# A change to a kernel

A Trainium2 kernel in Tile for eight cores. Each change is traced through the code before it is run; then its result is given, and at the end why.

## The inputs

From the reference program:

~~~python
D_MODEL = 1024
BATCH = 1
SEQ = 512
DEPTH = 2
GRID_W = 64
CTX_LEN = 256
EPS = 1e-6
DA_HEADS = 4
DA_HEAD_DIM = 64
DA_V_DIM = 2 * DA_HEAD_DIM
DA_WIDTH = DA_HEADS * 2 * DA_HEAD_DIM
ROPE_AXIS_DIM = DA_HEAD_DIM // 2
ROPE_THETA = 10000.0
Q_BLOCK = 128
CM_CHUNK = 128
CM_GROUPS = 4
CM_WIDTH = 512
CM_GROUP_W = CM_WIDTH // CM_GROUPS
FN_GROUPS = 4
FN_WIDTH = 512
FN_GROUP_W = FN_WIDTH // FN_GROUPS
N_BRANCH = 3
BRANCH_W = 512
SPLIT_POINTS = [DA_WIDTH, 2 * DA_WIDTH, 3 * DA_WIDTH, 3 * DA_WIDTH + CM_WIDTH,
                3 * DA_WIDTH + 2 * CM_WIDTH, 3 * DA_WIDTH + 2 * CM_WIDTH + FN_WIDTH]
IN_COLS = SPLIT_POINTS[-1] + N_BRANCH * D_MODEL
PEER_HEADS = 8
PEER_KEYS = 128
PEER_EXPERTS = PEER_KEYS * PEER_KEYS
PEER_QDIM = 256
PEER_HALF = PEER_QDIM // 2
PEER_TOPK = 16
PEER_TOKEN_BLOCK = 128
kernel_name = 'hybrid_diffattn_chunkmlp_fourier_peer_dit'
F32 = jnp.float32
_drawn_inputs = setup_float32
def setup_float32(seed: int = 0) -> dict:
    key = jax.random.key(0)
    ks = jax.random.split(key, 23)
    def nrm(k, shape, scale):
        return jax.random.normal(k, shape, F32) * scale
    D = D_MODEL
    return {
        'x': nrm(ks[0], (BATCH, SEQ, D), 1.0),
        'c': nrm(ks[1], (BATCH, D), 1.0),
        'ctx': nrm(ks[2], (BATCH, CTX_LEN, D), 1.0),
        'c_ctx': nrm(ks[3], (D,), 1.0),
        'w_ada': nrm(ks[4], (DEPTH, D, 6 * D), 0.5 * D ** -0.5),
        'b_ada': nrm(ks[5], (DEPTH, 6 * D), 0.02),
        'norm1_g': 1.0 + nrm(ks[6], (DEPTH, D), 0.02),
        'norm2_g': 1.0 + nrm(ks[7], (DEPTH, D), 0.02),
        'w_in': nrm(ks[8], (DEPTH, D, IN_COLS), D ** -0.5),
        'b_gate': nrm(ks[9], (DEPTH, N_BRANCH * D), 0.02),
        'q_norm_g': 1.0 + nrm(ks[10], (DEPTH, DA_HEAD_DIM), 0.02),
        'k_norm_g': 1.0 + nrm(ks[11], (DEPTH, DA_HEAD_DIM), 0.02),
        'lam_params': nrm(ks[12], (DEPTH, 4, DA_HEAD_DIM), 0.1),
        'subln_g': 1.0 + nrm(ks[13], (DEPTH, DA_V_DIM), 0.02),
        'cm_ln_g': 1.0 + nrm(ks[14], (DEPTH, CM_WIDTH), 0.02),
        'cm_w_s': nrm(ks[15], (DEPTH, CM_GROUPS, CM_CHUNK, CM_CHUNK), CM_CHUNK ** -0.5),
        'cm_b_s': 1.0 + nrm(ks[16], (DEPTH, CM_GROUPS, CM_CHUNK), 0.02),
        'w_branch': nrm(ks[17], (DEPTH, N_BRANCH, BRANCH_W, D), BRANCH_W ** -0.5),
        'w_out': nrm(ks[18], (DEPTH, D, D), D ** -0.5),
        'peer_w_q': nrm(ks[19], (DEPTH, D, PEER_HEADS * PEER_QDIM), D ** -0.5),
        'peer_sub_keys': nrm(ks[20], (DEPTH, PEER_HEADS, 2, PEER_KEYS, PEER_HALF), PEER_HALF ** -0.5),
        'peer_u': nrm(ks[21], (DEPTH, PEER_EXPERTS, D), D ** -0.5),
        'peer_v': nrm(ks[22], (DEPTH, PEER_EXPERTS, D), PEER_HEADS ** -0.5),
    }
def setup_float32(seed=0):
    import zlib
    import numpy as np
    out = dict(_drawn_inputs(seed))
    spreads = {}
    factors = {'norm1_g': 5.229,
     'norm2_g': 29.254,
     'b_gate': 8.0,
     'q_norm_g': 8.0,
     'k_norm_g': 8.0,
     'lam_params': 7.072,
     'subln_g': 64.0,
     'cm_ln_g': 8.0,
     'cm_b_s': 8.0}
    for name, (base, spread) in spreads.items():
        noise = np.random.default_rng([zlib.crc32(name.encode()), seed]).standard_normal(out[name].shape)
        drawn = base * np.exp(spread * noise) if base else spread * noise
        out[name] = jnp.asarray(drawn.astype(out[name].dtype))
    for name, factor in factors.items():
        out[name] = (out[name] * factor).astype(out[name].dtype)
    return out
def setup_inputs():
    return {k: jnp.asarray(v).astype(jnp.bfloat16) for k, v in setup_float32(0).items()}
~~~

## The kernel

This version passes the check below. Parts that the changes do not touch are left out, as marked.

~~~python
import math
import numpy as np
import concourse.bass as bass
import concourse.tile as tile
from concourse import mybir
from concourse.kernels.custom_comms.mesh import (
    tile_mesh_allgather_device,
    tile_mesh_alltoall_device,
)
F32 = mybir.dt.float32
F16 = mybir.dt.float16
BF = mybir.dt.bfloat16
# ... lines 13 to 19 left out
GROUPS = [list(range(8))]
# ... lines 21 to 34 left out
def _tables():
# ... lines 36 to 51 left out
    for nm, n in (("dftx", 512), ("dftc", 256)):
# ... lines 53 to 55 left out
        t[nm] = np.stack([hi, lo], 2).reshape(n // 128, 128, 4 * n)
    c, s = dft(128)
    t["dftg"] = np.stack([np.concatenate([c[h * 64:h * 64 + 64], -s[h * 64:h * 64 + 64]], 0) for h in range(2)], 1).reshape(128, 256)
    return {k: np.ascontiguousarray(v, dtype=np.float16 if k in ("dftx", "dftc", "iota") else np.float32) for k, v in t.items()}
def kernel(tc, ins, outs):
    _body(tc, ins, outs[0])
def _body(tc, ins, out, dbg=None):
    nc = tc.nc
    V, A, P, T, S = nc.vector, nc.scalar, nc.gpsimd, nc.tensor, nc.sync
    tabs = {k: nc.inline_tensor(v, name="tab_" + k) for k, v in _tables().items()}
    I = {k: v[tuple(slice(None) for _ in v.shape)] for k, v in ins.items()}
    TB = {k: v[tuple(slice(None) for _ in v.shape)] for k, v in tabs.items()}
    O = out[tuple(slice(None) for _ in out.shape)]
    pid = S.partition_id()
    def dump(name, ap):
        if dbg is not None and name in dbg:
            d = dbg[name]
            S.dma_start(d[tuple(slice(None) for _ in d.shape)], ap)
# ... lines 74 to 78 left out
    with contextlib.ExitStack() as st:
# ... lines 80 to 82 left out
        dp = st.enter_context(tc.tile_pool(name="dr", bufs=1, space=bass.MemoryType.DRAM))
# ... lines 84 to 92 left out
        def rstd_of(ss, dim, npart, w, pool, nm):
            t_ = pool.tile([128, w], F32, name=nm + "_m", tag=nm + "_m")
            r_ = pool.tile([128, w], F32, name=nm + "_r", tag=nm + "_r")
            h_ = pool.tile([128, w], F32, name=nm + "_h", tag=nm + "_h")
            q_ = pool.tile([128, w], F32, name=nm + "_q", tag=nm + "_q")
# ... lines 98 to 102 left out
            for _ in range(3):
# ... lines 104 to 107 left out
        def rstd_pool(ss, dim, r0, r1, w, pool, nm):
            t_ = pool.tile([128, w], F32, name=nm + "_m", tag=nm + "_m")
            r_ = pool.tile([128, w], F32, name=nm + "_r", tag=nm + "_r")
# ... lines 111 to 113 left out
        def norm_rows(pool, r0, r1, nm):
            xs = pool.tile([96, 1024], F32, name="xs", tag=nm + "xs")
            s2 = pool.tile([96, 2], F32, name="s2", tag=nm + "s2")
# ... lines 117 to 120 left out
            r_ = rstd_pool(s2[r0:r1, 0:1], 1024, r0, r1, 1, pool, nm)
# ... lines 122 to 124 left out
        def rows_T(xs, r0, r1):
            nr = r1 - r0
            pvs = []
            for g0 in (0, 4):
# ... lines 129 to 132 left out
                pvs.append(pv)
            return pvs
        def modulate_rows(pool, l, r0, r1, pvs, aff, j, nm):
            nr = r1 - r0
            h32 = pool.tile([128, 8, nr], F32, name="h32", tag=nm + "h32")
# ... lines 138 to 151 left out
        def send_pair(pool, hv, dst, nm):
            hl = pool.tile([128, 2, 8, 32], F16, name="hl", tag=nm + "hl", bufs=2)
# ... lines 154 to 156 left out
        def send_rows(pool, l, r0, r1, xs, aff, j, dst, nm, mid=None):
            pvs = rows_T(xs, r0, r1)
            if mid is not None:
                mid()
            h32 = modulate_rows(pool, l, r0, r1, pvs, aff, j, nm)
            for i, p in enumerate(range(r0 // 32, r1 // 32)):
                if p == 2 and r0 < 64:
                    modulate_ctx(l, h32, pvs, aff, j)
                send_pair(pool, h32[:, :, i * 32:i * 32 + 32], dst[p], nm)
        halls = {}
        def pieces(key, npair):
            if key not in halls:
                hx = wp.tile([128, 3, 4096], F16, name="hx", tag="hx")
                halls[key] = [hx[:, p].rearrange("p (r z k c) -> p r z k c", r=8, z=2, k=8) for p in range(npair)]
            return halls[key]
# ... lines 172 to 183 left out
        gate = dp.tile([1, 16], F16, name="gate")
# ... lines 185 to 204 left out
        ident = const("ident", [128, 128], F32, TB["ident"])
# ... lines 206 to 209 left out
        iota32 = ap.tile([128, 128], F16, name="iota32")
        S.dma_start(iota32[:], TB["iota"])
        cosT = const("cosT", [128, 512], F32, TB["cos"])
        sinT = const("sinT", [128, 512], F32, TB["sin"])
# ... lines 214 to 216 left out
        chl = ap.tile([128, 8, 2, 2], F16, name="chl")
# ... lines 218 to 227 left out
            md = ap.tile([128, 6, 2], F32, name="md", tag="md", bufs=2)
            V.tensor_add(md[:], mt[:], pmv[:, :, 1, :])
            V.tensor_tensor(md[:], md[:], ba[:, l].unsqueeze(2).to_broadcast([128, 6, 2]), OP.add)
            ag(modT[:, l].rearrange("p (r f) -> p r f", r=8), md[:].rearrange("p t v -> p (t v)"), "R p f -> S p R f")
        def mod_scr(l):
            pt = ps()
            T.transpose(pt[:96, :128], modT[:, l, :], ident[:])
            ms = ap.tile([96, 128], F32, name="ms", tag="ms", bufs=1)
            A.copy(ms[:], pt[:96, :128])
            S.dma_start(scr[l][:], ms[:])
        A1, A2 = {}, {}
        def mod_aff(l, js=(1, 4)):
            for j in js:
                d_, g_ = (A1, g1b) if j == 1 else (A2, g2b)
                d_[l] = const(f"A{j}_{l}", [128, 8, 2])
                V.tensor_scalar(d_[l][:], modv[:, l, j], 1.0, None, OP.add)
                V.tensor_tensor(d_[l][:], d_[l][:], g_[:, l].unsqueeze(2).to_broadcast([128, 8, 2]), OP.mult)
        mhalf = const("mhalf", [128, 16], F32)
        V.memset(mhalf[:], -0.5)
        identh = const("identh", [128, 128], F16)
        identb = const("identb", [128, 128], BF)
        iotar = const("iotar", [128, 128, 16], F16)
        selm = const("selm", [128, 176], F16)
        self_ = const("self_", [128, 16], F32)
        ones = const("ones", [128, 1], F32)
        ecst = const("ecst", [128, 16], F32)
        def late_consts():
            V.tensor_copy(identh[:], ident[:])
            V.tensor_copy(identb[:], ident[:])
            V.memset(ones[:], 1.0)
            V.memset(ecst[:], math.e)
            V.tensor_copy(iotar[:], iota32[:].unsqueeze(2).to_broadcast([128, 128, 16]))
            V.memset(selm[:], 0.0)
            V.tensor_reduce(self_[:], ident[:].rearrange("p (r a) -> p a r", a=16), AX.X, OP.add)
            V.tensor_copy(selm[:, 80:96], self_[:])
        modv = modT[:].rearrange("p l (j k v) -> p l j k v", j=6, v=2)
        def mod_rows(l, j):
            t_ = wp.tile([96, 1024], F32, name="mrow", tag="mrow", bufs=1)
            src = scr[l][:].rearrange("(j k v) p -> j v k p", j=6, v=2)
            for v, lo, hi in ((0, 0, 64), (1, 64, 96)):
                s_ = src[j, v].unsqueeze(0)
                S.dma_start(t_[lo:hi, :].rearrange("q (k p) -> q k p", k=8), s_.to_broadcast([hi - lo, 8, 128]))
            return t_
        def transpose_rows(src, nrow, nk, dst_cb):
            for g0 in range(0, nk, 4):
                pt = ps()
                v = pt[:].rearrange("p (g c) -> p g c", g=4)
                gn = min(4, nk - g0)
                for g in range(gn):
                    T.transpose(v[:, g, :nrow], src(g0 + g), ident[:nrow, :nrow])
                dst_cb(g0, gn, v[:, :gn, :nrow])
        ov = O.rearrange("b (n r a) d -> (b n) a r d", r=8, a=16)
        for l in range(2):
            last = l == 1
            li = 0.8 - 0.6 * math.exp(-0.3 * l)
            nt = 4 if last else 6
            no = nt * 16
            man = contextlib.ExitStack()
            man.enter_context(tc.manual_schedule(engines=ALL))
            with tc.tile_pool(name="ph1", bufs=1) as p1:
                qk = p1.tile([128, 6, 2, 64], F32, name="qk")
                vhl = p1.tile([128, 6, 2, 128], F16, name="vhl")
                zuv = p1.tile([128, 6, 128], F32, name="zuv")
                zfz = p1.tile([128, 6, 2, 2, 128], F16, name="zfz")
                bgb = p1.tile([128, 3], BF, name="bgb")
                bg = p1.tile([128, 3], F32, name="bg")
                wsb = p1.tile([128, 128], BF, name="wsb")
                wsT = p1.tile([128, 128], BF, name="wsT")
                bsb = p1.tile([128, 1], BF, name="bsb")
                bs = p1.tile([128, 1], F32, name="bs")
                lng_b = p1.tile([128, 64], BF, name="lng_b")
                qkgb = p1.tile([128, 128], BF, name="qkgb")
                qkg = p1.tile([128, 2, 64], F32, name="qkg")
                lpb = p1.tile([128, 256], BF, name="lpb")
                sgb = p1.tile([128, 128], BF, name="sgb")
                subg = p1.tile([128, 128], F32, name="subg")
                nlam = p1.tile([128, 1], F32, name="nlam")
                sq = p1.tile([128, 6, 2, 64], F32, name="sq")
                hl16 = p1.tile([128, 6, 5, 64], F16, name="hl16")
# ... lines 307 to 313 stand in the diff
                        S.dma_start(t_, src.unsqueeze(0).to_broadcast([128, src.shape[0]]))
                    bl(qkgb[:, 0:64], I["q_norm_g"][l])
                    bl(qkgb[:, 64:128], I["k_norm_g"][l])
                    S.dma_start(lng_b[:], I["cm_ln_g"][l:l + 1, bass.ds(pid * 64, 64)].to_broadcast([128, 64]))
                    S.dma_start(bgb[:], I["b_gate"][l].rearrange("(n c d) -> c d n", n=3, d=128)[bass.ds(pid, 1)].rearrange("c d n -> (c d) n"))
                    S.dma_start(bsb[:], I["cm_b_s"][l].rearrange("g p -> p g"))
# ... lines 320 to 335 stand in the diff
                    V.tensor_copy(bg[:], bgb[:])
                    V.tensor_copy(bs[:], bsb[:])
                    pw = ps(BF)
                    T.transpose(pw[:, :128], wsb[:], identb[:])
                    A.copy(wsT[:], pw[:, :128])
                    lpv = lpb[:].rearrange("p (a b d) -> p a b d", a=2, b=2)
                    lpp = p1.tile([128, 2, 64], F32, name="lpp")
                    V.tensor_mul(lpp[:], lpv[:, :, 0], lpv[:, :, 1])
                    lps = p1.tile([128, 2], F32, name="lps")
                    V.tensor_reduce(lps[:], lpp[:], AX.X, OP.add)
                    lpe = p1.tile([128, 2], F32, name="lpe")
                    A.activation(lpe[:], lps[:], AF.Exp)
                    V.tensor_sub(nlam[:], lpe[:, 1:2], lpe[:, 0:1])
                    V.tensor_scalar(nlam[:], nlam[:], -li, None, OP.add)
                    V.tensor_scalar(subg[:], sgb[:], 1.0 - li, None, OP.mult)
                ys = p1.tile([128, 8, no], F32, name="ys")
# ... lines 352 to 363 stand in the diff
                    A.copy(ys[:, :, n0 * 16:(n0 + nn) * 16].rearrange("p r (n a) -> p n r a", a=16),
                           py[:, :L_].rearrange("p (n r a) -> p n r a", r=8, a=16))
                rqs = {}
                def prep_a(n0, n1):
                    m = n1 - n0
                    V.tensor_mul(sq[:, n0:n1], qk[:, n0:n1], qk[:, n0:n1])
                    qs = p1.tile([128, 2 * m], F32, name="qs", tag="qs", bufs=2)
                    V.tensor_reduce(qs[:], sq[:, n0:n1].rearrange("p n a d -> p (n a) d"), AX.X, OP.add)
                    rqs[n0] = rstd_pool(qs[:], 64, 0, 128, 2 * m, p1, f"qk{n0}")
                def prep_b(n0, n1):
                    m = n1 - n0
                    rq = rqs[n0]
                    V.tensor_tensor(qk[:, n0:n1], qk[:, n0:n1], rq[:].rearrange("p (n a) -> p n a", a=2).unsqueeze(3).to_broadcast([128, m, 2, 64]), OP.mult)
                    V.tensor_tensor(qk[:, n0:n1].rearrange("p n a d -> p n (a d)"), qk[:, n0:n1].rearrange("p n a d -> p n (a d)"), qkg[:].rearrange("p a d -> p (a d)").unsqueeze(1).to_broadcast([128, m, 128]), OP.mult)
                    if n0 < 4:
                        x1 = min(n1, 4)
                        qx = qk[:, n0:x1].rearrange("p n a d -> p (n a d)")
                        sx = sq[:, n0:x1].rearrange("p n a d -> p (n a d)")
                        qv = qx.rearrange("p (g h i) -> p g h i", h=2, i=16)
                        sv = sx.rearrange("p (g h i) -> p g h i", h=2, i=16)
                        snv = sinT[:, n0 * 128:x1 * 128].rearrange("p (g h i) -> p g h i", h=2, i=16)
                        V.tensor_mul(sv[:, :, 0], qv[:, :, 1], snv[:, :, 0])
                        V.tensor_mul(sv[:, :, 1], qv[:, :, 0], snv[:, :, 1])
                        V.tensor_mul(qx, qx, cosT[:, n0 * 128:x1 * 128])
                        V.tensor_add(qx, qx, sx)
                    A.copy(hl16[:, n0:n1, 0:4:2], qk[:, n0:n1])
                    A.copy(hl16[:, n0:n1, 3], qk[:, n0:n1, 1])
                    V.tensor_sub(hl16[:, n0:n1, 1:5:3], qk[:, n0:n1], hl16[:, n0:n1, 0:4:2])
                with tc.tile_pool(name="ph1h", bufs=1) as ph, tc.tile_pool(name="ph1x", bufs=1) as p2:
                    hp = ph.tile([128, 6, 2, 8, 8, 16], F16, name="hp")
                    hall = pieces(l, 3)
                    if l == 0:
                        A.copy(xo[:], xr)
                        mod_mm(0)
                        xs = norm_rows(p2, 0, 96, "n1")
                        send_rows(p2, 0, 0, 96, xs, A1, 0, hall, "n1", lambda: mod_aff(0, (1,)))
# ... lines 400 to 412 stand in the diff
                        V.tensor_copy(hp[:, n].rearrange("p z k r a -> p r (z k) a"), hall[n // 2][:, :, :, :, m * 16:m * 16 + 16].rearrange("p r z k a -> p r (z k) a"))
                    def chunk_a(n):
                        full = n < nt
                        c0, c1 = (0, 448) if full else (64, 256)
                        pa = ps()
                        for k in range(8):
                            for z in range(2):
                                T.matmul(pa[:, c0:c1], hp[:, n, z, k].rearrange("p r a -> p (r a)"), wi[:, k, c0:c1], start=k == 0 and z == 0, stop=k == 7 and z == 1)
                        if full:
                            A.copy(qk[:, n], pa[:, 0:128].rearrange("p (a d) -> p a d", a=2))
                            A.activation(zuv[:, n], pa[:, 256:384], AF.Gelu)
                            V.tensor_copy(zfz[:, n, 0, 0, 0:64], pa[:, 384:448])
                            V.tensor_sub(zfz[:, n, 1, 0, 0:64], pa[:, 384:448], zfz[:, n, 0, 0, 0:64])
                            V.tensor_copy(zfz[:, n, :, 1, 64:128], zfz[:, n, :, 0, 0:64])
                        else:
                            A.copy(qk[:, n, 1], pa[:, 64:128])
                        A.copy(vhl[:, n, 0], pa[:, 128:256])
                        V.tensor_sub(vhl[:, n, 1], pa[:, 128:256], vhl[:, n, 0])
                    if last:
                        V.memset(qk[:, 4:6, 0], 1.0)
                    P.memset(zfz[:, :, :, 0, 64:128], 0.0)
                    P.memset(zfz[:, :, :, 1, 0:64], 0.0)
                    relay(0)
                    relay(1)
                    if l == 0:
                        small_compute()
                    for n in range(4):
                        chunk_a(n)
                        if l == 1 and n == 0:
                            small_compute()
                        if n + 2 < 4 or l == 0:
                            relay(n + 2)
# ... lines 445 to 454 stand in the diff
                    fft("dftx", 0, 4)
                    prep_b(0, 4)
                    if l == 0:
                        mod_scr(0)
                        mod_scr(1)
                    if l == 1:
                        relay(4)
                        relay(5)
                    chunk_a(4)
                    chunk_a(5)
                with tc.tile_pool(name="ph1b", bufs=1) as p2:
                    wb = nonlocal_wb[0]
                    def qkT(n0, n1):
                        m = n1 - n0
                        pt, pl = psg(F16), psg(F16)
                        for i in range(m):
                            T.transpose(pt[:, i * 128:i * 128 + 128], hl16[:, n0 + i, 0:2].rearrange("p z d -> p (z d)"), identh[:])
                            T.transpose(pt[:, (m + i) * 128:(m + i) * 128 + 128], hl16[:, n0 + i, 2:4].rearrange("p z d -> p (z d)"), identh[:])
                            T.transpose(pl[:64, i * 128:i * 128 + 128], hl16[:, n0 + i, 4], identh[:])
                        A.copy(qst[:, n0 * 128:n1 * 128], pt[:, :m * 128])
                        V.tensor_copy(kst[:, n0 * 128:n1 * 128], pt[:, m * 128:2 * m * 128])
                        A.copy(klo[:, n0 * 128:n1 * 128], pl[:64, :m * 128])
                    prep_a(4, 6)
                    zu, zv = zuv[:, :, 0:64], zuv[:, :, 64:128]
                    st_ = p2.tile([128, 2, 6], F32, name="st_")
                    V.memset(st_[:], 0.0)
                    sqz = p2.tile([128, 6, 64], F32, name="sqz")
                    V.tensor_reduce(st_[:, 0, :nt], zv[:, :nt], AX.X, OP.add)
                    V.tensor_mul(sqz[:, :nt], zv[:, :nt], zv[:, :nt])
                    V.tensor_reduce(st_[:, 1, :nt], sqz[:, :nt], AX.X, OP.add)
                    stg = p2.tile([128, 8, 12], F32, name="stg")
                    ag(stg[:], st_[:].rearrange("p a n -> p (a n)"), "R p f -> S p R f")
                    prep_b(4, 6)
                    if not last:
                        fft("dftc", 4, 2)
                    yrv = p2.tile([128, 8, no], F32, name="yrv")
                    a2a(yrv[:], ys[:], "R p S f -> S p R f")
                    qkT(0, 4)
                    msnd = p2.tile([128, nt, 64], F32, name="msnd")
                    mrcv = p2.tile([128, 8, 64], F32, name="mrcv")
                    def chunk_mix():
                        sts = p2.tile([128, 2, 6], F32, name="sts")
                        V.tensor_reduce(sts[:].rearrange("p a n -> p (a n)"), stg[:].rearrange("p r f -> p f r"), AX.X, OP.add)
                        mu = p2.tile([128, 6], F32, name="mu")
                        V.tensor_scalar(mu[:], sts[:, 0], 1.0 / 512, None, OP.mult)
                        mu2 = p2.tile([128, 6], F32, name="mu2")
                        V.tensor_mul(mu2[:], mu[:], mu[:])
                        var = p2.tile([128, 6], F32, name="var")
                        V.scalar_tensor_tensor(var[:], sts[:, 1], 1.0 / 512, mu2[:], OP.mult, OP.subtract)
                        V.tensor_scalar(var[:], var[:], 0.0, None, OP.max)
                        rv = rstd_of(var[:], 1.0, 128, 6, p2, "ln")
                        vn = sqz
                        V.tensor_tensor(vn[:, :nt], zv[:, :nt], mu[:, :nt].unsqueeze(2).to_broadcast([128, nt, 64]), OP.subtract)
                        V.tensor_tensor(vn[:, :nt], vn[:, :nt], rv[:, :nt].unsqueeze(2).to_broadcast([128, nt, 64]), OP.mult)
                        V.tensor_tensor(vn[:, :nt], vn[:, :nt], lng_b[:].unsqueeze(1).to_broadcast([128, nt, 64]), OP.mult)
                        vnh = p2.tile([128, 2, nt, 64], F16, name="vnh")
                        A.copy(vnh[:, 0], vn[:, :nt])
                        V.tensor_sub(vnh[:, 1], vn[:, :nt], vnh[:, 0])
                        return vnh
                    def chunk_mm(vnh):
                        pc = psg()
                        for z in range(2):
                            T.matmul(pc[:, :nt * 64], wsT[:], vnh[:, z].rearrange("p n c -> p (n c)"), start=z == 0, stop=z == 1)
                        V.scalar_tensor_tensor(msnd[:], pc[:, :nt * 64].rearrange("p (n c) -> p n c", c=64), bs[:, 0:1], zu[:, :nt], OP.add, OP.mult)
                        a2a(mrcv[:no], msnd[:], "R (S a) n f -> S (n a) R f", a=16, n=nt)
                    osnd = p2.tile([128, nt, 128], F32, name="osnd")
                    orcv = p2.tile([128, 8, 128], F32, name="orcv")
                    gsnd = [p2.tile([128, 8, no], F32, name=f"gsnd{b}") for b in range(3)]
                    grcv = [p2.tile([128, 8, no], F32, name=f"grcv{b}") for b in range(3)]
                    nj = nt // 2
                    def gate_unit(b, j):
                        pgt = psg()
                        src, dst = hall[j], gsnd[b][:, :, 32 * j:32 * j + 32]
                        for k in range(8):
                            for z in range(2):
                                T.matmul(pgt[:, :256], wi[:, k, 448 + b * 128:576 + b * 128], src[:, :, z, k], start=k == 0 and z == 0, stop=k == 7 and z == 1)
                        A.activation(dst, pgt[:, :256].rearrange("p (r c) -> p r c", r=8), AF.Identity, bias=bg[:, b:b + 1])
                        if j == nj - 1:
                            a2a(grcv[b][:], gsnd[b][:], "R p S f -> S p R f")
                    Pts, PTs, rzs = {}, {}, {}
                    def chunks_of(n):
                        return ((0, 512), (512, 256)) if n < 4 else ((512, 256),)
                    def att_s(n):
# ... lines 538 to 540 left out
                        for ci, (k0, kn) in enumerate(chs):
# ... lines 542 to 545 left out
                            pS.append(p_)
# ... lines 547 to 551 left out
                        Pt = Pts[n] = p2.tile([128, 768], F16, name="Pt", tag="Pt", bufs=2)
# ... lines 553 to 556 left out
                    def att_t(n):
                        rz, zz, nch = rzs[n]
                        kts = range(6) if n < 4 else (4, 5)
                        pT = psg(F16)
                        for i_, kt in enumerate(kts):
                            T.transpose(pT[:, i_ * 128:i_ * 128 + 128], Pts[n][:, kt * 128:kt * 128 + 128], identh[:])
                        PTs[n] = p2.tile([128, 768], F16, name="PT", tag="PT", bufs=2)
# ... lines 564 to 569 left out
                    def att_o(n):
                        kts = list(range(6)) if n < 4 else [4, 5]
# ... lines 572 to 577 left out
                    brT = p2.tile([128, 12, 2, 96], F16, name="brT")
# ... lines 579 to 583 left out
                    gate_unit(*units.pop(0))
# ... lines 585 to 587 left out
                    for n in range(nt):
                        if n + 1 < nt:
                            att_s(n + 1)
                        if len(units) > nj:
                            gate_unit(*units.pop(0))
# ... lines 593 to 597 left out
                    while len(units) > nj:
                        gate_unit(*units.pop(0))
# ... lines 600 to 607 left out
                    while units:
                        gate_unit(*units.pop(0))
# ... lines 610 to 619 left out
                    gyT = p2.tile([128, 8, 2, no], F16, name="gyT")
                    pys = {}
                    def y_mm(b):
                        for half in range(2):
                            py = ps()
                            for dc in range(4):
                                d_ = (half * 4 + dc) * 128
                                for k in range(4):
                                    for z in range(2):
                                        T.matmul(py[:, dc * no:dc * no + no], wb[:, b * 4 + k, d_:d_ + 128], brT[:, b * 4 + k, z, :no], start=k == 0 and z == 0, stop=k == 3 and z == 1)
# ... lines 630 to 683 left out
            with tc.tile_pool(name="ph2", bufs=1) as p1:
                act = p1.tile([128, 16, nt // 2, 8, 32], F16, name="act")
                h2x = pieces((l, 2), nt // 2)
                Ga = [p1.tile([128, 8, 256], F16, name=f"Ga{n}") for n in range(nt)]
# ... lines 688 to 711 left out
                with tc.tile_pool(name="ph2a", bufs=1) as p2:
# ... lines 713 to 716 left out
                    send_rows(p2, l, 0, no, xs, A2, 3, h2x, "n2")
# ... lines 718 to 761 left out
                with tc.tile_pool(name="ph2b", bufs=1) as p2:
# ... lines 763 to 766 left out
                        cand = p2.tile([128, 256], F32, name="cand", tag="cand", bufs=1)
                        V.tensor_tensor(cand[:].rearrange("p (a b) -> p a b", a=16), v16[:, 0].unsqueeze(2).to_broadcast([128, 16, 16]), v16[:, 1].unsqueeze(1).to_broadcast([128, 16, 16]), OP.add)
                        ts = p2.tile([128, 16], F32, name="ts", tag="ts", bufs=2)
                        pos = p2.tile([128, 16], U16, name="pos", tag="pos", bufs=2)
                        V.max(ts[:, 0:8], cand[:])
                        V.max_index(pos[:, 0:8], ts[:, 0:8], cand[:])
                        t_ = p2.tile([128, 256], F32, name="cnd2", tag="cnd2", bufs=1)
                        V.match_replace(t_[:], ts[:, 0:8], cand[:], -3.0e38)
                        V.max(ts[:, 8:16], t_[:])
                        dts = p2.tile([128, 16], F32, name="dts", tag="dts", bufs=2)
                        V.tensor_scalar(dts[:], ts[:], ts[:, 0:1], None, OP.subtract)
                        ex = p2.tile([128, 16], F32, name="ex", tag="ex", bufs=2)
                        P.tensor_tensor(ex[:], ecst[:], dts[:], OP.pow)
                        V.max_index(pos[:, 8:16], ts[:, 8:16], t_[:])
                        sels[n] = (ex, pos)
                    def tc_(n):
                        ex, pos = sels.pop(n)
                        i16 = i16s[n]
                        sel = p2.tile([128, 3, 16], F32, name="sel", tag="sel", bufs=2)
                        i16f = p2.tile([128, 2, 16], F16, name="i16f", tag="i16f", bufs=2)
                        V.tensor_copy(i16f[:], i16[:])
                        pr = p2.tile([128, 2, 16], U16, name="pr", tag="pr", bufs=2)
                        V.tensor_single_scalar(pr[:, 0], pos[:], 4, OP.logical_shift_right)
                        V.tensor_single_scalar(pr[:, 1], pos[:], 15, OP.bitwise_and)
                        prf = p2.tile([128, 2, 16], F16, name="prf", tag="prf", bufs=2)
                        V.tensor_copy(prf[:], pr[:])
                        eq = p2.tile([128, 2, 16, 16], F16, name="eq", tag="eq", bufs=1)
                        for c in range(2):
                            V.tensor_tensor(eq[:, c], prf[:, c].unsqueeze(1).to_broadcast([128, 16, 16]), iotar[:, 0:16], OP.is_equal)
                        V.tensor_tensor(eq[:], eq[:], i16f[:].unsqueeze(3).to_broadcast([128, 2, 16, 16]), OP.mult)
                        V.tensor_reduce(sel[:, 0:2], eq[:].rearrange("p c r s -> p c s r"), AX.X, OP.add)
                        gz = p2.tile([128, 1], F32, name="gz", tag="gz", bufs=2)
                        V.tensor_reduce(gz[:], ex[:], AX.X, OP.add)
                        V.reciprocal(gz[:], gz[:])
                        V.tensor_scalar(sel[:, 2], ex[:], gz[:], None, OP.mult)
                        rl = p2.tile([16, 8, 48], F32, name="rl", tag="rl", bufs=1)
                        a2a(rl[:], sel[:].rearrange("p c k -> p (c k)"), "R (S a) f -> S a R f", a=16)
                        rls[n] = rl
                    Lsts, obs, Gss = {}, {}, {}
                    rlcs = {}
                    def rlcopy(n):
                        rlcs[n] = p2.tile([16, 3, 128], F32, name="rlc", tag="rlc", bufs=1)
                        A.copy(rlcs[n][:].rearrange("p c (r k) -> p c r k", r=8), rls[n][:].rearrange("p r (c k) -> p c r k", c=3))
                    def rlt(n):
                        rlc = rlcs[n]
                        pl = psg()
                        for c in range(3):
                            T.transpose(pl[:, c * 16:c * 16 + 16], rlc[:, c], ident[:16, :16])
                        Lsts[n] = p2.tile([128, 3, 16], F16, name="Lst", tag="Lst", bufs=2)
                        A.copy(Lsts[n][:].rearrange("p c t -> p (c t)"), pl[:, :48])
                    def hot(n):
                        oa = p2.tile([128, 128, 16], F16, name="oa", tag="oa", bufs=2)
                        ob = p2.tile([128, 128, 16], F16, name="ob", tag="ob", bufs=2)
                        def bc(c):
                            return Lsts[n][:, c].unsqueeze(1).to_broadcast([128, 128, 16])
                        V.tensor_tensor(ob[:], iotar[:], bc(1), OP.is_equal)
                        V.tensor_tensor(oa[:], iotar[:], bc(0), OP.is_equal)
                        V.tensor_tensor(oa[:], oa[:], bc(2), OP.mult)
                        obs[n] = (oa, ob)
                    def gmat(n):
                        oa, ob = obs[n]
                        Gs = p2.tile([128, 128, 16], F16, name="Gs", tag="Gs", bufs=2)
                        for t0 in range(0, 16, 4):
                            pg = psg()
                            pgv = pg[:].rearrange("p (i t) -> p i t", t=4)
                            for t in range(4):
                                T.matmul(pgv[:, :, t], ob[:, :, t0 + t], oa[:, :, t0 + t], start=True, stop=True)
                            A.copy(Gs[:, :, t0:t0 + 4], pgv)
                        Gss[n] = Gs
                    def g_send(n):
                        a2a(Ga[n][:], Gss.pop(n)[:].rearrange("p (s i) t -> p s (i t)", s=8), "R p S f -> S p R f")
                    def ev_lists(n):
                        rlt(n)
                        if n + 1 < nt:
                            tb(n + 1)
                        hot(n)
                        if n + 1 < nt:
                            tc_(n + 1)
                        if n - 1 in Gss:
# ... lines 846 to 852 stand in the diff
                            _, kind, n = pend.pop(0)
                            (ev_lists, gmat, rlcopy)[kind](n)
                            if kind == 1 and n >= nt - 2:
                                for q in sorted(Gss):
                                    g_send(q)
                    tb(0)
                    tc_(0)
                    vw = wp.tile([128, 16, 1024], BF, name="vw", tag="big")
                    for i in range(16):
                        fire(te * i)
                        S.dma_start(vw[:, i], I["peer_v"][l, i * 128:i * 128 + 128, :])
                        if i > 0 and i + 3 < 16:
                            tp(i + 3)
                        for gs in ((0, 1), (2,))[:ng - 1]:
                            ph = ps()
                            for gi, g in enumerate(gs):
                                for k in range(8):
                                    T.matmul(ph[:, gi * 256:gi * 256 + 256], uts[i][:, k], h2x[g][:, :, 0, k], start=k == 0, stop=k == 7)
                            w_ = len(gs) * 256
                            A.activation(act[:, i, gs[0]:gs[0] + len(gs)].rearrange("p g r c -> p (g r c)"), ph[:, :w_], AF.Gelu)
                    if l == 0:
                        wi = new_wi()
                        wi_parts(1, wi, slice(0, 9))
                    prs, ans = {}, {}
                    pxs = {}
                    def an_of(n):
                        ans[n] = p2.tile([128, 16, 8, 16], F16, name="an", tag="oa", bufs=2)
                        V.tensor_tensor(ans[n][:], act[:, :, n // 2, :, (n % 2) * 16:(n % 2) * 16 + 16], Ga[n][:].rearrange("p r (i t) -> p i r t", i=16), OP.mult)
                    def vred(n, pool, gtt):
                        g = n // 2
                        if n % 2 == 0:
                            pxs[g] = [ps(), ps()]
                        r0, m = g * 32, g * 32 + 32
                        for d2 in range(2):
                            for z in range(2):
                                T.matmul(pxs[g][d2][:m], selm[:, 80 - 16 * n:80 - 16 * n + m], prs[n][:, z, d2 * 512:d2 * 512 + 512], start=n % 2 == 0 and z == 0, stop=n % 2 == 1 and z == 1)
                        if n % 2 == 1:
                            for q4 in range(4):
                                sl = slice(q4 * 256, q4 * 256 + 256)
                                gt = pool.tile([96, 256], F32, name="gt", tag=gtt, bufs=1)
                                V.tensor_mul(gt[r0:m], pxs[g][q4 // 2][r0:m, q4 % 2 * 256:q4 % 2 * 256 + 256], m5[r0:m, sl])
                                V.tensor_add(xo[r0:m, sl], xo[r0:m, sl], gt[r0:m])
                    xas = {}
                    def out_pair(p):
                        r0, r1 = 32 * p, 32 * p + 32
                        xb = p2.tile([64, 1024], BF, name="xb", tag="xb", bufs=1)
                        V.tensor_copy(xb[r0:r1], xo[r0:r1])
                        if not xas:
                            xas[0] = p2.tile([64, 8, 1024], BF, name="xa", tag="xa")
                        xa = xas[0]
                        ag(xa[r0:r1], xb[r0:r1], "R p f -> S p R f")
                        for n in (2 * p, 2 * p + 1):
                            S.dma_start(ov[n], xa[n * 16:n * 16 + 16])
                    def after_pair(p):
                        if last:
                            out_pair(p)
                        else:
                            nxt[p] = norm_rows(p2, 32 * p, 32 * p + 32, "n1")
                    nxt = {}
                    fire(te * 16)
                    an_of(0)
                    for n in range(nt):
                        if n > 0:
                            fire(te * 16 + tv * n)
                        pse = p2.tile([128, 2, 1024], F16, name="pse", tag="Gs", bufs=2)
                        for d2 in range(2):
                            sl = slice(d2 * 512, d2 * 512 + 512)
                            pv_ = ps()
                            for i in range(16):
                                T.matmul(pv_[:], ans[n][:, i].rearrange("p r a -> p (r a)"), vw[:, i, sl], start=i == 0, stop=i == 15)
                            A.copy(pse[:, 0, sl], pv_[:])
# ... lines 924 to 936 stand in the diff
                                after_pair(n // 2 - 1)
                    if last:
                        vred(nt - 1, p2, "gt")
                        after_pair(nt // 2 - 1)
                    else:
                        def vred_tail(pool, vred=vred):
                            vred(5, pool, "gt")
            man.close()
            if l == 0:
                dump("x2", xo[:])
~~~

## The check

Each version is built for the chip and then run in the instruction-level simulator with its race detector on. The run must end, and the outputs must be finite and agree with the reference within bounds. A version can fail by a data race, a semaphore race, a deadlock, NaN or inf, wrong values, a read of memory that it has not written, or a refusal by the build. The simulator fills memory that was never written with NaN and refuses most reads of bytes that still belong to an earlier tile. Tile gives a tile its slot at its first write; tiles of one tag take their slots in the order in which the code first writes them, while other ready work may be reordered; a deadlock over slots is found when the kernel is built.

## Change 1, to the kernel above

~~~diff
--- before.py
+++ after.py
@@ -307,7 +307,7 @@
                 qst = p1.tile([128, 768], F16, name="qst")
                 kst = p1.tile([128, 768], F16, name="kst")
                 klo = p1.tile([64, 768], F16, name="klo")
-                nonlocal_wb = []
+                nonlocal_wb, nonlocal_D, Dcs = [], [], []
                 wbs = I["w_branch"][l].rearrange("b (k p) d -> p (b k) d", p=128)
                 def smalls():
                     def bl(t_, src):
@@ -320,16 +320,25 @@
                     S.dma_start(wsb[:], I["cm_w_s"][l].rearrange("g p q -> p (g q)"))
                     bl(lpb[:], I["lam_params"][l].rearrange("a d -> (a d)"))
                     bl(sgb[:], I["subln_g"][l])
-                def load_wb():
+                def load_D():
+                    for n in range(2):
+                        D = p1.tile([128, 2, 2, 512], F16, name="D", tag="D", bufs=2)
+                        nonlocal_D.append(D)
+                        S.dma_start(D[:], TB["dftx"][n].rearrange("p (c z l) -> p c z l", c=2, z=2))
+                def load_D2():
                     wb = wp.tile([128, 16, 1024], BF, name="wb", tag="big")
                     nonlocal_wb.append(wb)
-                    Ds = [p1.tile([128, 2, 2, 512], F16, name="D", tag="D", bufs=2) for _ in range(2)]
-                    Ds += [wb[:, 12 + 2 * i:14 + 2 * i].rearrange("p a c -> p (a c)").bitcast(F16).rearrange("p (c z l) -> p c z l", c=2, z=2) for i in range(2)]
-                    for n in range(4):
-                        nonlocal_wb.append(Ds[n])
-                        S.dma_start(Ds[n][:] if n < 2 else Ds[n], TB["dftx"][n].rearrange("p (c z l) -> p c z l", c=2, z=2))
+                    for n in range(2):
+                        D = wb[:, 12 + 2 * n:14 + 2 * n].rearrange("p a c -> p (a c)").bitcast(F16).rearrange("p (c z l) -> p c z l", c=2, z=2)
+                        nonlocal_D.append(D)
+                        S.dma_start(D, TB["dftx"][2 + n].rearrange("p (c z l) -> p c z l", c=2, z=2))
+                def load_Dc():
+                    Dc = p1.tile([128, 2, 2, 512], F16, name="D", tag="D", bufs=2)
+                    Dcs.append(Dc[:].rearrange("p a b l -> p (a b l)").rearrange("p (n c z l) -> p n c z l", n=2, c=2, z=2))
+                    S.dma_start(Dcs[0].rearrange("p n c z l -> p n (c z l)"), TB["dftc"].rearrange("n p f -> p n f"))
+                def load_wb():
                     for k in range(12):
-                        S.dma_start(wb[:, k], wbs[:, k])
+                        S.dma_start(nonlocal_wb[0][:, k], wbs[:, k])
                 def small_compute():
                     V.tensor_scalar(qkg[:, 0], qkgb[:, 0:64], 0.125, None, OP.mult)
                     V.tensor_copy(qkg[:, 1], qkgb[:, 64:128])
@@ -352,12 +361,11 @@
                 def fft(nm, n0, nn):
                     L_ = nn * 128
                     py = psg()
-                    if nm == "dftc":
-                        Dc = p1.tile([128, 2, 2, 512], F16, name="D", tag="D", bufs=2)
-                        Dcv = Dc[:].rearrange("p a b l -> p (a b l)").rearrange("p (n c z l) -> p n c z l", n=2, c=2, z=2)
-                        S.dma_start(Dcv.rearrange("p n c z l -> p n (c z l)"), TB[nm].rearrange("n p f -> p n f"))
                     for n in range(nn):
-                        D = nonlocal_wb[1 + n] if nm == "dftx" else Dcv[:, n]
+                        D = nonlocal_D[n] if nm == "dftx" else Dcs[0][:, n]
+                        if nm == "dftx" and n == 2 and not last:
+                            load_Dc()
+                            load_wb()
                         for c in range(2):
                             for i_, (zs, zd) in enumerate(((0, 0), (1, 0), (0, 1))):
                                 T.matmul(py[:, :L_], zfz[:, n0 + n, zs, c], D[:, c, zd], start=n == 0 and c == 0 and i_ == 0, stop=n == nn - 1 and c == 1 and i_ == 2)
@@ -400,13 +408,17 @@
                         mod_aff(0, (4,))
                         late_consts()
                     smalls()
-                    S.dma_start(gate[:], hall[0][0:1, 0, 0, 0, 0:16])
+                    S.dma_start(gate[:], hall[l][0:1, 0, 0, 0, 0:16])
                     if l == 0:
                         wi_parts(0, wi, slice(6, 9))
                         for k in range(0, 8, 2):
                             S.dma_start(wab[:, 1, k:k + 2], wan[1, :, k:k + 2])
                         dftg = const("dftg", [128, 2, 128], F32, TB["dftg"].rearrange("p (h c) -> p h c", h=2))
+                        load_D()
                     else:
+                        load_D()
+                        load_D2()
+                        S.dma_start(gate[:], hall[2][0:1, 0, 0, 0, 0:16])
                         load_wb()
                     def relay(n):
                         m = n % 2
@@ -445,10 +457,10 @@
                         if l == 1 and n == 1:
                             vred_tail(p2)
                             xs = norm_rows(p2, 64, 96, "n1")
-                        if l == 0 and n == 2:
+                        if l == 0 and n == 1:
                             mod_mm(1)
                             mod_aff(1)
-                            load_wb()
+                            load_D2()
                     if l == 1:
                         send_rows(p2, 1, 64, 96, xs, A1, 0, hall, "n1")
                     prep_a(0, 4)
@@ -846,7 +858,7 @@
                             g_send(n - 1)
                         if n + 2 < nt:
                             ta(n + 2)
-                    te, tv, td = (3.75 if nt == 6 else 2.65), 9.6, 10.2
+                    te, tv, td = (4.4 if nt == 6 else 3.3), 9.6, 10.6
                     pend = sorted([(td * n + 11, 2, n) for n in range(nt)] + [(td * n + 14, 0, n) for n in range(nt)] + [(td * n + 21.5, 1, n) for n in range(nt)])
                     def fire(now):
                         while pend and pend[0][0] <= now:
@@ -924,13 +936,13 @@
                             if d2 == 0 and n + 1 < nt:
                                 an_of(n + 1)
                             V.tensor_sub(pse[:, 1, sl], pv_[:], pse[:, 0, sl])
-                        for p in list(nxt):
-                            send_rows(p2, 1, 32 * p, 32 * p + 32, nxt.pop(p), A1, 0, pieces(1, 3), "n1")
                         if not last and n == nt - 1:
                             prs[n] = wp.tile([128, 2, 1024], F16, name="prl", tag="wq")
                         else:
                             prs[n] = p2.tile([128, 2, 1024], F16, name="prc", tag="ob", bufs=2)
                         a2a(prs[n][:].rearrange("p z f -> p (z f)"), pse[:].rearrange("p z f -> p (z f)"), "R (S a) f -> S (R a) f", a=16)
+                        for p in list(nxt):
+                            send_rows(p2, 1, 32 * p, 32 * p + 32, nxt.pop(p), A1, 0, pieces(1, 3), "n1")
                         if n > 0:
                             vred(n - 1, p2, "gt")
                             if n % 2 == 0:
~~~

### Trace

1. The hunks in order.
 - Setup: `nonlocal_wb, nonlocal_D, Dcs` become three lists.
 - Loads: `load_wb` splits into `load_D` (p1 tag "D", bufs=2), `load_D2` (wp tag "big", rows 12 to 15 of `wb`), `load_Dc` (a third "D" tile) and `load_wb` (rows 0 to 11).
 - `fft`: operands come from `nonlocal_D` or `Dcs`; `load_Dc` and `load_wb` are issued at n == 2 of "dftx" in layer 0.
 - Gate: `hall[0]` becomes `hall[l]`; layer 1 gets a second gate read, of `hall[2]`, before `load_wb()`.
 - Layer-0 trigger moves from n == 2 to n == 1 and calls `load_D2`.
 - Timing constants `te` and `td` grow.
 - `send_rows` for `nxt` moves behind the `a2a` of `prs[n]`.

2. "D" slots. Do three tiles on two slots lock up? `load_D` writes D0 and D1. In layer 0 `load_Dc` writes the third tile from inside `fft("dftx", 0, 4)` at n == 2, when the matmuls of n = 0 and n = 1 are already issued. The third tile takes D0's slot, whose last reader is the n = 0 matmul with `D[:, c, zd]`, earlier on TensorE. The S queue waits for that matmul, and nothing before it needs the later S loads. `Dcs[0][:, n]` is appended before `fft("dftc", 4, 2)`. Layer 1 never calls "dftc" because of `if not last`. Closed.

3. `nonlocal_D` indices. Layer 0: `load_D` fills 0 and 1 before the relays, and `load_D2` fills 2 and 3 in the chunk loop at n = 1. Layer 1: `load_D(); load_D2()` back to back. Each view is [128, 2, 2, 512]: two rows of 1024 bf16 are 2048 fp16, which is 2·2·512. The bitcast is 2 bytes to 2 bytes. `fft` reads index 0..3 after all four loads. Rows 12 to 15 and rows 0 to 11 are disjoint, and `wb = nonlocal_wb[0]` is read after both. `mod_mm(1)` still precedes `load_D2`. What held the "big" slot earlier in layer 0 is in left-out lines; the printed order stays matmul first, load after. Closed.

4. Gate with `hall[l]`. For l = 0 it reads piece 0, which the `send_rows(p2, 0, 0, 96, ...)` above has filled. For l = 1 it reads piece 1. Layer 0's tail has `nxt[p] = norm_rows(...)` for p = n//2 - 1 at n = 2 and n = 4, so p = 0 and p = 1, and `nxt.pop(p)` sends both into `pieces(1, 3)`, in trips n = 3 and n = 5. Piece 1 is therefore written before layer 1 starts. Closed.

5. Gate with `hall[2]`, layer 1 only. Who has written piece 2 by then? `pieces(1, 3)` creates one new "hx" tile of [128, 3, 4096] and hands out three views. The layer-0 tail fills views 0 and 1 only. For the third pair, layer 0 ends with `vred_tail`, which merely defines `vred(5, pool, "gt")`; `after_pair(2)` is never called with n ≤ 5, because the loop calls `after_pair(n // 2 - 1)` and n = 6 is not reached.
 The third pair is made in layer 1: inside the chunk loop at n == 1, `vred_tail(p2)` and `xs = norm_rows(p2, 64, 96, "n1")`; after the loop, `send_rows(p2, 1, 64, 96, xs, A1, 0, hall, "n1")`. In it `range(2, 3)` gives p = 2, so `send_pair` writes `dst[2]`, that is `hall[2]`.
 The new line `S.dma_start(gate[:], hall[2][0:1, 0, 0, 0, 0:16])` stands in the `else` arm before `relay(0)`, the chunk loop and that send.

6. Could something make that read wait for the later write? The dependencies are recorded as instructions are traced, so a read traced first gets no edge from a write traced later; it only makes the later write wait for it. `relay(4)` and `relay(5)` read `hall[4 // 2]` after the send, which confirms where the legitimate write is. The slot itself is already owned by this tile through pieces 0 and 1, but the 32 bytes at row 0 of piece 2 have no write under this tile. They hold either an earlier "hx" tile's data (layer 0's pieces had three pairs in `pieces(0, 3)` and `pieces((0, 2), 3)`) or NaN, depending on the slot count of the pool, which is left out. Both are refused by the check. That `gate` is only a dump in DRAM does not alter the read.

7. Timing constants, nt = 6: gmat(n) at 10.6n + 21.5, lists at 10.6n + 14, `rlcopy` at 10.6n + 11. `fire(70.4)` runs gmat 0..4 and lists 0..5; gmat(5) at 74.5 runs in `fire(80.0)` of n = 1. `rlcopy(n+1)` at 10.6n + 21.6 now falls after gmat(n); `rlc` (bufs=1) was read by `rlt(n)` before that, and `rl` is copied before `tc_(n+2)` rewrites it.
 Does `an_of(1)` in trip 0 hang on the tag "oa"? It takes the slot of `ans[0]`, which waits for the matmuls of trip 0 on TensorE. Ahead of gmat(5) there stand only the matmuls of trip 0, which need `an_of(0)` in oa4's slot, free after gmat(4). ScalarE's copies for gmat(5) do not need the stalled VectorE either. The Gs5 tile takes Gs4's slot, already sent. The two `pv_` tiles of trip 0 stay unread by VectorE meanwhile; the slot count of `ps` is left out. `an_of(5)` in trip 4 comes after `g_send(5)`.
 For nt = 4, `fire(52.8)` leaves gmat(3) at 53.3 to `fire(62.4)`: the same shape. The old constants already left gmat(4) at 62.3 beyond `fire(60)`, with `an_of(1)` waiting on the matmuls of trip 0, so the old order had the same wait and completed it by the same chain.

8. The moved `send_rows`. It now follows the `a2a` of `prs[n]`; it reads `xs` and A1 and writes `pieces(1, 3)`. `nxt` is filled later in the trip, so the pop still happens in the next trip, and at n = 5 it still empties p = 1. `ps()` calls keep their order, since `a2a` takes none in the printed lines. Nothing opens here.

9. Weighing. The slot rotation and the moved loads hold in the printed lines. The read of `hall[2]` in layer 1 is issued before the sole write to that piece, on every schedule and every core. The forecast is a refused read of bytes not yet written for this tile, when the second layer starts.

Verdict before the run: it reads memory that it has not written, or goes out of bounds (chance of passing: 7 in 100).

### Result

The version read memory that it had not written, or went out of bounds.

~~~text
concourse.bass_interp.WorkerFailure: Worker process crashed during simulation: 1 (exit code 1), 2 (exit code 1), 3 (exit code 1), 4 (exit code 1), 5 (exit code 1), 6 (exit code 1), 7 (exit code 1), 8 (exit code 1)
Worker 1 raised RuntimeError: Attempt to read data for sbuf tensor hx_3288 (id: 377) accessed memory that's potentially conflicting with
- hx_1554 (line 169, id: 165)
(The other workers' errors are in this exception's `raised`, and on stderr.)
~~~

## Trying a fix

Steps 5 and 6 found it. `hx_3288` (id 377), named by worker 1, is likely the tile of `pieces(1, 3)`; `hx_1554` (id 165) is the earlier owner of the bytes. The second gate read and the `load_wb()` it holds back belong behind the send of rows 64 to 96.

~~~diff
--- before.py
+++ after.py
@@ -419,6 +419,4 @@
                         load_D()
                         load_D2()
-                        S.dma_start(gate[:], hall[2][0:1, 0, 0, 0, 0:16])
-                        load_wb()
                     def relay(n):
                         m = n % 2
@@ -464,4 +462,6 @@
                     if l == 1:
                         send_rows(p2, 1, 64, 96, xs, A1, 0, hall, "n1")
+                        S.dma_start(gate[:], hall[2][0:1, 0, 0, 0, 0:16])
+                        load_wb()
                     prep_a(0, 4)
                     fft("dftx", 0, 4)
~~~

The gate read is now traced after the write of piece 2, so it waits for the gathered data. Rows 0 to 11 of `wb` are still loaded before `y_mm` reads them, and "dftx" needs only rows 12 to 15 and the two "D" tiles. No tile or slot is added. What remains is a second fault hidden by this one, in the timing constants or the early loads, or a wait of the S queue on left-out collective code. Chance of passing: 85 in 100.

The patched version passed the check.

The pass confirms that piece 2 is read after its send and that no later fault was hidden behind the first. The patch cures the order and keeps the rest of change 1; in layer 1 it gives up issuing `load_wb()` before the relays and the chunk loop. The first gate read, of `hall[l]`, needs no mending. That `hx_3288` is the tile of `pieces(1, 3)` was marked as likely; the patch moves no other read of an "hx" tile than that of `hall[2]`, so the pass bears it out. The patched version was not run on a chip.

## Why change 1 failed

The rule that decides is that most reads of bytes still belonging to an earlier tile are refused, this DMA's among them; it comes from the check and the message. Before the change, layer 1's one gate read took `hall[0]`, which layer 0's tail had sent, and piece 2 was first read by `relay(4)`, behind its send.

On a chip the read would fetch stale bytes into `gate`, whose printed uses are only as a destination; from those lines only the checker objects. A chip was not run.

The trace in hindsight. The forecast was right. Step 5 decided it, by placing the gate read against the one send that fills piece 2; step 6 added that a later write gives an earlier read no edge.

Recount of step 7: 10.6·5 + 21.5 = 74.5, 10.6·4 + 21.5 = 63.9, 10.6·3 + 21.5 = 53.3, and the old 10.2·4 + 21.5 = 62.3 against 60 all hold.

Step 6 left open "an earlier "hx" tile's data" or NaN, "depending on the slot count"; the message settles it as an earlier tile's bytes. Steps 3 and 7 leaned on left-out lines for the "big" slot and the `ps` slots. The patched version keeps the other parts of the change, so its pass supports the closures of steps 2, 3, 4, 7 and 8 in the simulator.

To carry over. When a DMA is added only to hold a queue until a buffer arrives, check view by view that the write it should wait for stands earlier in the code; one tile cut into several views may be only partly filled at that point.
